# A change to a kernel

A Trainium2 kernel in raw Bass. Each change is traced through the code before it is run; then its result is given, and at the end why.

## The inputs

From the reference program:

~~~python
D_MODEL = 1024
BATCH = 1
SEQ = 1024
DEPTH = 1
CHUNK = 64
RET_HEADS = 8
RET_DQK = 64
RET_DV = 128
SB_HEADS = 8
SB_DH = 64
SB_BLOCK = 128
D_FF = 4 * D_MODEL
ROPE_BASE = 10000.0
EPS = 1e-6
RET_QK = RET_HEADS * RET_DQK
RET_V = RET_HEADS * RET_DV
SB_W = SB_HEADS * SB_DH
IN_SPLITS = (RET_QK, RET_QK, RET_V, RET_V, SB_W, SB_W, SB_W, D_MODEL, D_MODEL)
D_IN = 2 * RET_QK + 2 * RET_V + 3 * SB_W + 2 * D_MODEL
kernel_name = "hybrid_retention_stickbreaking_block"
_drawn_inputs = setup_inputs
def setup_inputs(seed: int = 0) -> dict:
    key = jax.random.key(seed)
    ks = jax.random.split(key, 18)
    nrm = jax.random.normal
    f32 = jnp.float32
    x = nrm(ks[0], (BATCH, SEQ, D_MODEL), f32)
    c = nrm(ks[1], (BATCH, D_MODEL), f32)
    offset = jax.random.randint(ks[2], (BATCH, 1), 0, 256, dtype=jnp.int32) * CHUNK
    positions = (offset + jnp.arange(SEQ, dtype=jnp.int32)[None, :]).astype(jnp.int32)
    ada_w = nrm(ks[3], (DEPTH, D_MODEL, 6 * D_MODEL), f32) * D_MODEL ** -0.5
    ada_b = 0.01 * nrm(ks[4], (DEPTH, 6 * D_MODEL), f32)
    pre_mix_g = 1.0 + 0.02 * nrm(ks[5], (DEPTH, D_MODEL), f32)
    post_mix_g = 1.0 + 0.02 * nrm(ks[6], (DEPTH, D_MODEL), f32)
    pre_ffn_g = 1.0 + 0.02 * nrm(ks[7], (DEPTH, D_MODEL), f32)
    post_ffn_g = 1.0 + 0.02 * nrm(ks[8], (DEPTH, D_MODEL), f32)
    w_in = nrm(ks[9], (DEPTH, D_MODEL, D_IN), f32) * D_MODEL ** -0.5
    ret_gn_g = 1.0 + 0.02 * nrm(ks[10], (DEPTH, RET_V), f32)
    w_ret_branch = nrm(ks[11], (DEPTH, RET_V, D_MODEL), f32) * RET_V ** -0.5
    w_sb_branch = nrm(ks[12], (DEPTH, SB_W, D_MODEL), f32) * SB_W ** -0.5
    w_out = nrm(ks[13], (DEPTH, D_MODEL, D_MODEL), f32) * D_MODEL ** -0.5
    w_ff1 = nrm(ks[14], (DEPTH, D_MODEL, D_FF), f32) * D_MODEL ** -0.5
    w_ff2 = nrm(ks[15], (DEPTH, D_FF, D_MODEL), f32) * D_FF ** -0.5
    return {"x": x, "c": c, "positions": positions, "ada_w": ada_w, "ada_b": ada_b,
            "pre_mix_g": pre_mix_g, "post_mix_g": post_mix_g, "pre_ffn_g": pre_ffn_g,
            "post_ffn_g": post_ffn_g, "w_in": w_in, "ret_gn_g": ret_gn_g,
            "w_ret_branch": w_ret_branch, "w_sb_branch": w_sb_branch, "w_out": w_out,
            "w_ff1": w_ff1, "w_ff2": w_ff2}
def setup_inputs(seed=0):
    import zlib
    import numpy as np
    out = dict(_drawn_inputs(seed))
    spreads = {}
    factors = {'ada_b': 3.199,
     'pre_mix_g': 3.441,
     'post_mix_g': 4.805,
     'pre_ffn_g': 53.121,
     'post_ffn_g': 81.11,
     'ret_gn_g': 60.729}
    for name, (base, spread) in spreads.items():
        noise = np.random.default_rng([zlib.crc32(name.encode()), seed]).standard_normal(out[name].shape)
        drawn = base * np.exp(spread * noise) if base else spread * noise
        out[name] = __import__('jax').numpy.asarray(drawn.astype(out[name].dtype))
    for name, factor in factors.items():
        out[name] = (out[name] * factor).astype(out[name].dtype)
    return out
~~~

## The kernel

This version passes the check below. Parts that the changes do not touch are left out, as marked.

~~~python
import math
from contextlib import ExitStack
import numpy as np
import concourse.bass as bass
from concourse import mybir
P = 128
D = 1024
S = 1024
T = S // P
KC = D // P
HALF = 512
CHUNK = 64
# ... lines 13 to 15 left out
IN_SPLITS = (512, 512, 1024, 1024, 512, 512, 512, D, D)
# ... lines 17 to 49 left out
ADA_V = 8
# ... lines 51 to 57 left out
C_C, C_PREMIX, C_PREFFN, C_ADAB, C_GN = 0, 8, 16, 24, 72
C_KDEC, C_ROW2, C_ROW, C_CHUNK, C_FREQ, C_END = 80, 88, 96, 104, 108, 140
MIX = [(c, slice(0, S)) for c in (4, 5, 6, 7, 0, 1)] + [(c, slice(th * HALF, (th + 1) * HALF)) for th in range(2) for c in (2, 3)]
# ... lines 61 to 65 left out
STICK_TILE = ([("q", 0, 0), ("k", 0, 0)] +
# ... lines 67 to 73 left out
STICK_BESIDE = {
    0: ((2, 0, 8), (3, 0, 8)), 1: ((4, 0, 8), (5, 0, 8)), 2: ((6, 0, 8),), 3: ((7, 0, 8), (8, 0, 8)), 4: ((9, 0, 8),),
    5: ((10, 0, 4),), 6: ((10, 4, 8),), 7: ((11, 0, 8),), 8: ((12, 0, 4),), 9: ((12, 4, 8),), 10: ((13, 0, 8),),
    12: ((14, 0, 5),), 13: ((14, 5, 8), (15, 0, 3)), 14: ((15, 3, 8),), 15: ((16, 0, 4),), 16: ((16, 4, 8),), 17: ((17, 0, 4),),
    18: ((17, 4, 8),), 19: ((18, 0, 8),), 20: ((19, 0, 8),), 21: ((20, 0, 8),), 22: ((21, 0, 8),),
    24: ((22, 0, 5),), 25: ((22, 5, 8), (23, 0, 3)), 26: ((23, 3, 8),), 27: ((24, 0, 8),), 28: ((25, 0, 8),), 29: ((26, 0, 4),),
    30: ((26, 4, 8),), 31: ((27, 0, 8),), 32: ((28, 0, 4),), 33: ((28, 4, 8),), 34: ((29, 0, 8),),
# ... lines 81 to 87 stand in the diff
P1, P4, P6, P5, P7, P3, P2 = range(7)
P_FSLOT = (0, 1, 2, 0, 1, 2, 0)
P_WSLOT = (0, 1, 2, 3, 0, 1, 2)
H_ORDER = ((0, 0), (0, 1), (1, 0), (1, 1), (2, 0), (2, 1), (3, 1), (3, 0))
# ... lines 92 to 106 left out
LAST_T = (4, 5, 6, 7, 0, 1, 2, 3)
SUM_SLOT = tuple((p + 1) % 3 for p in range(8))
# ... lines 109 to 142 left out
        self.eng, self.sem, self.n, self.add = eng, sem, 0, None
# ... lines 144 to 148 left out
        self.add, self.first, self.per = it * per, self.n, per
    def leave(self, turns):
        assert self.n - self.first == self.per, (self.n - self.first, self.per)
        self.n, self.add = self.first + turns * self.per, None
def build_block(nc, x, wstream, ada, ada_rows, smalls, pos, ident, maskd, dprime, adab, postg, out, m1_dram, mods, x2_dram, ops, aops):
# ... lines 154 to 157 left out
    with ctx:
        def sem(name):
            return ctx.enter_context(nc.semaphore(name))
        def sb(name, shape, dt, c=ctx):
            return c.enter_context(nc.sbuf_tensor(name, shape, dt))
# ... lines 163 to 167 left out
        id_f = sb("id_f", [P, P], f32)
        sm = sb("sm", [P, C_END], f32)
        scale2 = sb("scale2", [P, KC], f32)
        shift2 = sb("shift2", [P, KC], f32)
        silu_c = sb("silu_c", [P, KC], f32)
# ... lines 173 to 177 left out
        with ExitStack() as c:
            a_hi = sb("a_hi", [P, KC, S], f32r, c)
            a_lo = sb("a_lo", [P, KC, S], f32r, c)
        with ExitStack() as c:
# ... lines 182 to 188 stand in the diff
            gtg2 = sb("gtg2", [P, D], f32, c)
            hs = sb("hs", [P, 2, HALF], f32, c)
            with ExitStack() as c2:
                f_hi = sb("f_hi", [P, 3, 2, HALF], f32r, c2)
                f_lo = sb("f_lo", [P, 3, 2, HALF], f32r, c2)
            with ExitStack() as c2:
                fs_f = sb("fs_f", [P, 6, D], f32, c2)
        sb("region_a", [P, 2 * KC * S], f32)
        extra = sb("extra", [P, 2, 4, HALF], f32r)
        with ExitStack() as c:
            xs = sb("xs", [P, T, D], f32, c)
            sb("start_gap", [P, 4 * D], f32, c)
            sq = sb("sq", [P, D], f32, c)
# ... lines 202 to 206 left out
            sb("vs_gap", [P, D], f32, c)
            scale1 = sb("scale1", [P, KC], f32, c)
            shift1 = sb("shift1", [P, KC], f32, c)
# ... lines 210 to 265 left out
        def sum_parts(k, n):
            slot, cols = SUM_SLOT[2 * k + n // 2], slice(n % 2 * HALF, (n % 2 + 1) * HALF)
            return f_hi[:, slot, n % 2, :], f_lo[:, slot, n % 2, :], fs_f[:, 3 + slot, cols]
# ... lines 269 to 282 left out
        ps = ctx.enter_context(nc.psum_tensor("ps", [P, 8, HALF], f32))
        pg = ps[:, 0:4, :]
        px = ps[:, 4:8, :]
        o_banks = ps[:, 3:5, 0:RET_DV]
# ... lines 287 to 293 stand in the diff
            return 2 * ((n + 1) % 2) + h
        def a_place(at):
            return m1[:, at, :] if at < 8 else raw[:, at - 8, :]
        def gated(c, th):
# ... lines 298 to 300 left out
        def tile_bank(n):
            return ps[:, n, :] if n < 2 else ps[:, 3, :] if n % 2 == 0 else ps[:, 7, :]
        def z_bank(x, w):
            return ps[:, x % 3, 0:w]
# ... lines 305 to 310 left out
        ada_sum, n1_sc = sem("ada_sum"), sem("n1_sc")
        ada_acc, ada_row_in = sem("ada_acc"), [sem(f"ada_row_in{n}") for n in range(ADA_RING)]
        ada_mm, ada_ev, mods_out = sem("ada_mm"), sem("ada_ev"), sem("mods_out")
        act_own, dve_own = sem("act_own"), sem("dve_own")
        ang_ready, trig_done = sem("ang_ready"), sem("trig_done")
        n1_root, n1_x, n1_tr, n1_split = sem("n1_root"), sem("n1_x"), sem("n1_tr"), sem("n1_split")
        ada_in = [sem(f"ada_in{n}") for n in range(ADA_V + 1)]
# ... lines 318 to 347 left out
        def _(sp):
            def load(src, slot, after):
                if after is not None:
                    sp.wait_ge(*after)
                sp.dma_start(raw[:, slot, :], src).then_inc(raw_full[slot], 16)
            xv = x.rearrange("(t p) d -> p t d", p=P)
# ... lines 354 to 360 stand in the diff
            load(wstream[1, :, :], 1, None)
            x_load(0, 0, 2)
            x_load(1, 2, 4)
            for n in range(ADA_V - 1):
                ada_load(n, 2 * n, 2 * n + 2)
            for n in range(ADA_V - 1, ADA_V + 1):
# ... lines 367 to 370 left out
            def ada_rows_in(lo, hi):
                for m in range(lo, hi):
# ... lines 373 to 547 left out
        def _(pool):
            def piece(n, use, slot, free):
                if free is not None:
                    pool.wait_ge(gemm_done, free)
                for h in range(2):
                    part = slice(h * RAW, (h + 1) * RAW)
# ... lines 554 to 558 left out
            nc.gpsimd.memset(zero[:, :], 0.0).then_inc(zero_set, 1)
            pool.wait_ge(zero_set, 1)
            for n in range(PC_GATE + 2):
                for h in range(2):
# ... lines 563 to 569 stand in the diff
                piece(PC_GATE + j, RAW_GATE // 2 + j + 1, j % 2, TL_GATE + free)
            def ret_sum(out_, in0, in1, op):
                nc.gpsimd.tensor_tensor(out_, in0, in1, op).then_inc(r_wsum, 1)
            def ret_high(n, slot, src):
# ... lines 574 to 764 left out
        def _(pe):
# ... lines 766 to 774 left out
            def piece_T(n, slot, xh, xl, free, bank=lambda j: pg[:, j % 4, :], chunks=KC, cols=256, order=TT, after=None):
                pe.wait_ge(w_split, 4 * n + 4)
                for j, (m, th) in enumerate(order):
                    if free(j) is not None:
                        pe.wait_ge(*free(j))
                    tile(bank(j),
                         lambda k: tuple(w[:, slot, k * cols + m * P:k * cols + (m + 1) * P] for w in (w_hi, w_lo)),
# ... lines 782 to 785 left out
            def piece_N(n, slot, xh, xl, free, chunks=KC, cols=256, after=None, tiles=range(T), bank=lambda t: pg[:, t % 4, 0:256], ready=None):
                pe.wait_ge(w_split, 4 * n + 4)
                for t in tiles:
                    if free(t) is not None:
                        pe.wait_ge(*free(t))
                    tile(bank(t),
                         lambda k: (xh[:, k, t * P:(t + 1) * P], xl[:, k, t * P:(t + 1) * P]),
                         lambda k: tuple(w[:, slot, k * cols:(k + 1) * cols] for w in (w_hi, w_lo)),
# ... lines 794 to 796 left out
            pe.sem_inc(gemm_done, 1)
            pe.wait_ge(masks_in, 32)
            pe.wait_ge(dve_own, 1)
            def x_transposed(u):
# ... lines 801 to 808 stand in the diff
                    last = nc.tensor.transpose(chunk_bank(u)[:, q * P:(q + 1) * P],
                                               x_slot(4 * th + q)[:, c * P:(c + 1) * P], id_f[:, :])
# ... lines 811 to 817 stand in the diff
                v, k = divmod(n, ADA_V)
# ... lines 819 to 839 stand in the diff
                return nc.tensor.matmul(outp, lo, r_hi_, start=False, stop=stop, skip_group_check=skip)
            def scores(U):
                G, k = divmod(U, N_UNITS)
                i, b0, b1, diagonal = UNITS[k]
# ... lines 844 to 848 left out
                hi, lo = qk_hi[G % 2], qk_lo[G % 2]
                for n, (a, b) in enumerate(((hi, hi), (lo, hi), (hi, lo))):
                    for h in range(2):
                        rows_ = slice(64 * h, 64 * h + 64)
                        last = nc.tensor.matmul(z_bank(2 * U + h, w), a[rows_, 0, i * P:(i + 1) * P], b[rows_, 1, b0 * P:b1 * P],
# ... lines 854 to 859 left out
            def weights_transposed(U):
# ... lines 861 to 864 left out
                for n in range(2 * (b1 - b0)):
                    h, b = divmod(n, b1 - b0)
                    for r in range(2):
                        part = slice(64 * r, 64 * r + 64)
# ... lines 869 to 889 left out
            def stick_tile(n, k0=0, k1=KC):
                kind, at, tok = STICK_TILE[n]
                piece = 3 * (at // 2) + 2 * (at % 2) if kind in "qk" else 3 * at + 1 if kind == "v" else PC_GATE
# ... lines 893 to 897 left out
                for k in range(k0, k1):
                    if kind == "v":
                        l, r_ = ((a[:, k, tok * P:(tok + 1) * P] for a in (a_hi, a_lo)), (w[:, slot, k * 256:(k + 1) * 256] for w in (w_hi, w_lo)))
                    else:
                        m, th = ("qk".index(kind), tok) if kind in "qk" else TT[tok]
                        l, r_ = ((w[:, slot, k * 256 + m * P:k * 256 + (m + 1) * P] for w in (w_hi, w_lo)),
                                 (a[:, k, th * HALF:(th + 1) * HALF] for a in (a_hi, a_lo)))
# ... lines 905 to 907 left out
            def gate_tile(j):
# ... lines 909 to 911 left out
                    pe.wait_ge(sg_done, 4 * ALL_UNITS - 4 + 2 * j)
                else:
                    pe.wait_ge(ev_act, EA_GATE + 3)
# ... lines 915 to 925 stand in the diff
                if U == 2:
                    pe.wait_ge(n1_split, 32)
                if U >= 2:
# ... lines 929 to 931 left out
                for n, k0, k1 in STICK_BESIDE.get(U, ()):
                    stick_tile(n, k0, k1)
                    for u in CHUNKS_AFTER.get(n, ()):
                        x_transposed(u)
                if U >= ALL_UNITS - 1:
                    gate_tile(U - ALL_UNITS + 1)
                if U >= 2:
                    times_v(U - 2)
            def ada_row(v):
                pe.wait_ge(ada_acc, 8 * v + 8)
                if v == 3:
                    pe.wait_ge(ada_ev, 2 + 2 * v)
                for hv in range(2):
                    last = nc.tensor.matmul(ada_bank(v, hv), ones[:, 0:1], acc[:, v, hv, :], start=True, stop=True)
                last.then_inc(ada_mm, 1)
            for g in range(GATE_G):
                ea, ev = EA_GATE + 8 * g, EV_GATE + 8 * g
                n = PC_GATE + 3 * g
                if g:
                    piece_T(n, g % 2, a_hi, a_lo, lambda j: (ev_dve, ev - 3 + j))
                    ada_row(1)
                    piece_T(n + 1, 1 - g % 2, a_hi, a_lo, lambda j: (ev_act, ea + j + 1))
# ... lines 954 to 957 left out
                piece_T(n + 2, g % 2, sbt_hi, sbt_lo, lambda j: (ev_act, ea + j + 5) if j < 4 else (ev_dve, ev + j - 3),
                        chunks=4, cols=HALF, order=tuple((m, th) for m in range(4) for th in range(2)))
                ada_row(3 * g)
            def ret_group(g):
                ea, ev = EA_RET + 8 * g, EV_RET + 12 * g
                def qk_transposed(i):
# ... lines 964 to 966 left out
                    for m in range(2):
                        last = nc.tensor.transpose(px[:, i % 2, m * P:(m + 1) * P], qk[:, i, m * P:(m + 1) * P], id_f[:, :])
# ... lines 969 to 972 left out
                def ret_product(n):
# ... lines 974 to 980 left out
                    for t in range(4):
                        if t % 2 == 0 and bank_free(n, t // 2) is not None:
                            pe.wait_ge(*bank_free(n, t // 2))
                        for k in range(4):
                            if o is not None:
                                cols = slice(k * HALF + t * P, k * HALF + (t + 1) * P)
                                left = (sum_hi[:, cols], sum_lo[:, cols])
                            else:
                                cols = slice(part[1] * HALF + t * P, part[1] * HALF + (t + 1) * P)
# ... lines 990 to 1229 left out
        def _(act):
            own = Steps(act, act_own)
            act.dma_start(id_f[:, :], ident[:, :]).then_inc(masks_in, 16)
            act.dma_start(msk_f[:, :], maskd[:, :]).then_inc(masks_in, 16)
            act.wait_ge(smalls_in, 32)
            nc.scalar.activation(silu_c[:, :], sm[:, C_C:C_C + KC], ACT.Sigmoid).then_inc(c_ready, 1)
# ... lines 1236 to 1241 left out
            def square_x(i):
                if i in (0, 2) or i >= 4:
                    act.wait_ge(x_rows_in[i // 2 if i < 4 else i - 2], 16)
                own(nc.scalar.activation(sq[:, :], x_slot(i), ACT.Square, scale=D ** -0.5, accum_out=tiny[:, i:i + 1]))
# ... lines 1246 to 1248 left out
            def scale_x(u):
                c = u % KC
                act.wait_ge(n1_tr, u + 1)
                nc.scalar.activation(chunk_bank(u), chunk_bank(u), ACT.Identity, bias=shift1[:, c:c + 1],
                                     scale=scale1[:, c:c + 1]).then_inc(n1_sc, 1)
            for i in range(4):
                square_x(i)
            root_x(0)
            act.wait_ge(n1_recip, 1)
            for i in range(4):
                nc.scalar.activation(x_slot(i), x_slot(i), ACT.Copy, scale=tiny[:, 24 + i:25 + i]).then_inc(n1_x, 1)
# ... lines 1260 to 1272 stand in the diff
                bank = tile_bank(n)
                act.wait_ge(gemm_done, TL_STICK + n + 1)
                if kind == "v":
                    nc.scalar.activation(vs[:, at, tok, :, :].rearrange("p a d -> p (a d)"), bank[:, 0:256], ACT.Copy).then_inc(ev_act, 1)
# ... lines 1277 to 1279 left out
                else:
                    nc.scalar.activation(qk_hi[at % 2][:, "qk".index(kind), tok * HALF:(tok + 1) * HALF], bank, ACT.Copy,
# ... lines 1282 to 1296 left out
            for u in CHUNKS_AFTER[1]:
                scale_x(u)
            for U in range(ALL_UNITS + 3):
# ... lines 1300 to 1320 left out
                for n, _, k1 in STICK_BESIDE.get(U, ()):
# ... lines 1322 to 1329 left out
                    for u in CHUNKS_AFTER.get(n, ()):
                        scale_x(u)
                if U in SUM_HIGH:
                    sums_high(*SUM_HIGH[U])
# ... lines 1334 to 1343 stand in the diff
                    if g == 0 and j < 4:
                        continue
                    m, th = TT[j % 4]
                    act.wait_ge(gemm_done, TL_GATE + GATE_TILES * g + j + 1)
# ... lines 1348 to 1363 left out
            def ret_copy(dst, bank, done):
                act.wait_ge(gemm_done, done)
                nc.scalar.activation(dst.rearrange("p t n -> p (t n)"), ps[:, bank, :], ACT.Copy).then_inc(ev_act, 1)
            def r_high(g, u):
                th, h = divmod(u, 2)
# ... lines 1369 to 1429 left out
            def a_copy(n, c, th):
                for m in range(4):
                    act.wait_ge(ar_mm, 4 if n == A_P1 else 4 * n + m + 1)
                    nc.scalar.activation(gated(c + m, th), ps[:, A_X[m], :], ACT.Copy).then_inc(ar_copy, 1)
# ... lines 1434 to 1457 left out
            for u, (c, cols) in enumerate(MIX):
                act.wait_ge(gl_mm, 2 + (4 * (u // 2 + 1) if u < 6 else 14 if u < 8 else 16))
                nc.scalar.activation(a_hi[:, c, cols], m1[:, c, cols], ACT.Copy).then_inc(mix_hi, 1)
            act.wait_ge(gemm_done, TL_OUT)
            xv = x.rearrange("(t p) d -> p t d", p=P)
            act.dma_start(gtg1, halves(mods[0:1, :].broadcast_to([P, D]))).then_inc(rows_in, 16)
            act.dma_start(x_hi[:, 0:2, :], halves(adab[2:3, :].broadcast_to([P, D]))).then_inc(rows_in, 16)
            act.dma_start(x_hi[:, 2:4, :], halves(postg[0:1, :].broadcast_to([P, D]))).then_inc(rows_in, 16)
# ... lines 1466 to 1523 left out
            def rows2_loads():
                act.dma_start(gtg2[:, :], mods[3:4, :].broadcast_to([P, D])).then_inc(rows2_in, 16)
                act.dma_start(adab2, adab[5:6, :].broadcast_to([P, D])).then_inc(rows2_in, 16)
                act.dma_start(postg2, postg[1:2, :].broadcast_to([P, D])).then_inc(rows2_in, 16)
# ... lines 1528 to 1540 left out
            def sums_high(k):
                for n, ready in enumerate((5, 6, 6, 8)):
                    hi, _, value = sum_parts(k, n)
                    act.wait_ge(s_val, 12 * k + ready)
                    nc.scalar.activation(hi, value, ACT.Copy).then_inc(s_hi, 1)
# ... lines 1546 to 1703 left out
            for d in range(2):
                cols = slice(d * HALF, (d + 1) * HALF)
# ... lines 1706 to 1711 left out
        def _(dve):
            own = Steps(dve, dve_own)
# ... lines 1714 to 1718 left out
            own(V.memset(uu[:, :, :, HALF:HALF + 1], 1.0))
            dve.wait_ge(smalls_in, 32)
            own(V.tensor_copy(pos_f[:, :], pos_i[:, :]))
            dve.wait_ge(c_ready, 1)
            V.tensor_tensor(silu_c[:, :], silu_c[:, :], sm[:, C_C:C_C + KC], ALU.mult).then_inc(c_ready, 1)
            dve.wait_ge(c_ready, 2)
            for i in range(T):
                last = V.tensor_scalar(ang[:, i, :], sm[:, C_FREQ:C_FREQ + 32], pos_f[:, i:i + 1], None, ALU.mult)
            own(last)
            big = 1.5 * 2.0 ** 23
            own(V.tensor_scalar(angk[:, :, :], ang[:, :, :], 1.0 / (2 * math.pi), big, ALU.mult, ALU.add))
            own(V.tensor_scalar(angk[:, :, :], angk[:, :, :], big, None, ALU.subtract))
            rest = 2 * math.pi
            for bits in (6, 15, 24, 40):
                part = math.floor(rest * 2.0 ** bits) / 2.0 ** bits if bits < 40 else float(np.float32(rest))
                rest -= part
                own(V.scalar_tensor_tensor(ang[:, :, :], angk[:, :, :], -part, ang[:, :, :], ALU.mult, ALU.add))
            pi = float(np.nextafter(np.float32(math.pi), np.float32(0)))
            V.tensor_scalar(ang[:, :, :], ang[:, :, :], pi, -pi, ALU.min, ALU.max).then_inc(ang_ready, 1)
            dve.wait_ge(ang_ready, 1)
            V.scalar_tensor_tensor(angk[:, :, :], ang[:, :, :], -1.0, ang[:, :, :], ALU.mult, ALU.max).then_inc(ang_ready, 1)
            dve.wait_ge(masks_in, 32)
            V.tensor_copy(id_b[:, :], id_f[:, :])
            own(V.tensor_copy(msk_b[:, :], msk_f[:, :]))
# ... lines 1743 to 1748 stand in the diff
                    continue
                v, k = divmod(n, ADA_V)
# ... lines 1751 to 1776 stand in the diff
            for i in range(4, T):
                V.tensor_scalar(x_slot(i), x_slot(i), tiny[:, 24 + i:25 + i], None, ALU.mult).then_inc(n1_x, 1)
            def low(n):
                kind, at, tok = STICK_TILE[n]
                m, cols = "qk".index(kind), slice(tok * HALF, (tok + 1) * HALF)
                dve.wait_ge(ev_act, EA_STICK + n + 1)
                V.scalar_tensor_tensor(qk_lo[at % 2][:, m, cols], tile_bank(n), 1.0 if m else SB_DH ** -0.5,
                                       qk_hi[at % 2][:, m, cols].bitcast(f32), ALU.mult, ALU.subtract).then_inc(qk_low, 1)
            def a_sums(k, start, end):
# ... lines 1786 to 1789 left out
                (h11, l11), (h21, l21), (h12, l12), (h22, l22) = (
                    tuple(a[:, c, th * HALF:(th + 1) * HALF].bitcast(f32) for a in (a_hi, a_lo))
# ... lines 1792 to 1820 left out
            for U in range(ALL_UNITS):
# ... lines 1822 to 1830 left out
                for h in range(2):
                    run = uu[:, slot, h, HALF - w:HALF if diagonal else HALF + 1][:, ::-1]
                    dve.wait_ge(sg_done, 4 * U + 2 * h + 1)
                    V.tensor_tensor_scan(run, run, run, 1.0, ALU.mult, ALU.bypass).then_inc(scan_done, 1)
# ... lines 1835 to 1839 left out
                V.tensor_tensor(sg[:, slot, :, 0:w], sg[:, slot, :, 0:w], uu[:, slot, :, HALF - w + 1:HALF + 1], ALU.mult).then_inc(a_done, 1)
# ... lines 1841 to 1845 left out
                if U == SUM_FIRST[0]:
                    dve.wait_ge(n1_split, 4 * KC)
# ... lines 1848 to 1856 left out
            def ada_step(m):
                v, hv, n = m // 8, m // 4 % 2, m % 4
                sums, slot = acc[:, v, hv, :], m % ADA_RING
# ... lines 1860 to 1873 left out
            for g in range(GATE_G):
                for m in range(12, 28) if g else range(4):
                    ada_step(m)
                for j in range(8):
# ... lines 1878 to 1881 left out
                    V.tensor_tensor(dst, pg[:, j % 4, :], dst, ALU.mult).then_inc(ev_dve, 1)
# ... lines 1883 to 1885 left out
            def ret_group(g, sub, it):
# ... lines 1887 to 1902 left out
                def add_bank(dst, bank, op, n, *after):
# ... lines 1904 to 1906 left out
                    V.tensor_tensor(flat, flat, ps[:, bank, :], op).then_inc(ev_dve, 1)
# ... lines 1908 to 1928 left out
                for i in range(T):
# ... lines 1930 to 1932 left out
                    V.tensor_tensor(st_sb[:, i % 2, :, :], s_banks, dp[:, sub, :, :], ALU.mult).then_inc(st_ready, 1)
                    if i < T - 1:
# ... lines 1935 to 1937 left out
                        else:
# ... lines 1939 to 1941 left out
                            V.scalar_tensor_tensor(state[:, i % 2, :], state[:, (i - 1) % 2, :], sm[:, ds(C_CHUNK + g, 1)], kv_bank,
                                                   ALU.mult, ALU.add).then_inc(state_done, 1)
# ... lines 1944 to 1953 left out
                for h in range(2):
                    V.tensor_scalar(tiny[:, 32 + 8 * h:40 + 8 * h], mv[:, h, :, 1], sm[:, ds(C_ROW2 + 2 * g + h, 1)], EPS,
                                    ALU.mult, ALU.add).then_inc(rvar_ready, 1)
# ... lines 1957 to 1962 left out
                for i in range(T):
                    for h in range(2):
                        part = qk[:, i, h * P:(h + 1) * P]
                        V.tensor_scalar(part, part, mv[:, h, i, 0:1], tiny[:, 64 + 8 * h + i:65 + 8 * h + i],
                                        ALU.subtract, ALU.mult).then_inc(rnorm_done, 1)
                for j in range(4):
                    m, th = TT[j]
                    dve.wait_ge(sig_done, 4 * g + j + 1)
                    V.scalar_tensor_tensor(gT[:, m, th * HALF:(th + 1) * HALF], pg[:, j % 4, :], sm[:, ds(C_GN + 2 * g + m, 1)],
                                           wide[:, j % 2, :], ALU.mult, ALU.mult).then_inc(ev_dve, 1)
                def low(u):
                    th, h = divmod(u, 2)
                    cols = slice(th * HALF, (th + 1) * HALF)
                    dve.wait_ge(r_hi_done, 4 * g + u + 1)
                    hi, lo = (t[:, ds(2 * g + h, 1), cols].rearrange("p a n -> p (a n)") for t in (r_hi, r_lo))
                    V.tensor_tensor(lo, wide[:, u % 2, :], hi.bitcast(f32), ALU.subtract).then_inc(r_lo_done, 1)
                dve.wait_ge(m1_out, 32)
                for u in range(4):
# ... lines 1981 to 1986 left out
                    V.tensor_tensor(wide[:, u % 2, :], px[:, u % 2, :], gT[:, h, th * HALF:(th + 1) * HALF], ALU.mult).then_inc(r_gated, 1)
# ... lines 1988 to 1998 left out
            def a_add(q, m):
# ... lines 2000 to 2004 left out
                V.tensor_tensor(dst, gated(m, 1) if q == 1 else dst, ps[:, A_BANKS[n][m], :], ALU.subtract if q == 2 else ALU.add).then_inc(ar_add, 1)
            def merge(i, after=None):
                g = MERGE_ORDER[i]
                for j in range(4):
                    m, th = TT[j]
                    c, cols = 2 * g + m, slice(th * HALF, (th + 1) * HALF)
                    dve.wait_ge(gemm_done, TL_MERGE + MERGE_TILES * i + j + 1)
                    dve.wait_ge(ar_sig, 4 * A_QUAD.index((c // 4, th)) + c % 4 + 1)
                    V.tensor_tensor(gated(c, th), ps[:, (A_X, A_Z)[i % 2][j], :], gated(c, th), ALU.mult).then_inc(ev_dve, 1)
                    dve.wait_ge(ev_dve, EV_MERGE + 4 * i + j + 1)
                    V.tensor_tensor(m1[:, c, cols], m1[:, c, cols], gated(c, th), ALU.add).then_inc(gl_mm, 1)
                    if after:
                        after(j)
            def split_mixed(lo, hi):
                for u in range(lo, hi):
                    c, cols = MIX[u]
                    dve.wait_ge(mix_hi, u + 1)
                    V.tensor_tensor(a_lo[:, c, cols], m1[:, c, cols], a_hi[:, c, cols].bitcast(f32), ALU.subtract).then_inc(mix_lo, 1)
# ... lines 2023 to 2025 left out
            V.tensor_tensor(shift2[:, :], shift2[:, :], sm[:, C_ADAB + 24:C_ADAB + 32], ALU.add).then_inc(cols_ready, 1)
# ... lines 2027 to 2059 left out
            V.tensor_tensor(gtg1, gtg1, x_hi[:, 2:4, :], ALU.mult).then_inc(gtg_ready, 1)
# ... lines 2061 to 2070 left out
            def norm_x2(t):
# ... lines 2072 to 2076 left out
                V.tensor_scalar(halves(xb[:, t - 4, :]) if t >= 4 else x_tile(t), halves(y[:, t, :]),
                                tiny[:, 40 + t:41 + t], None, ALU.mult).then_inc(n2_x, 1)
            def split_h2(u):
                th, c = divmod(u, KC)
                cols = slice(th * HALF, (th + 1) * HALF)
                dve.wait_ge(n2_sc, u + 1)
                V.tensor_copy(r_hi[:, c, cols], px[:, u % 4, :]).then_inc(n2_split, 1)
                dve.wait_ge(n2_split, 2 * u + 1)
                V.tensor_tensor(r_lo[:, c, cols], px[:, u % 4, :], r_hi[:, c, cols].bitcast(f32), ALU.subtract).then_inc(n2_split, 1)
# ... lines 2086 to 2090 left out
            def second_gate_row():
                dve.wait_ge(rows2_in, 48)
                own(V.tensor_tensor(gtg2[:, :], gtg2[:, :], adab2, ALU.add))
                V.tensor_tensor(gtg2[:, :], gtg2[:, :], postg2, ALU.mult).then_inc(gtg2_ready, 1)
# ... lines 2095 to 2108 left out
            def times_gain(d):
                cols, t = slice(d * HALF, (d + 1) * HALF), LAST_T[-1]
                dve.wait_ge(ff_ev, FF_EVS * (FF_G - 1) + 2 * T - 1 + d)
                V.tensor_tensor(y_gain[:, cols], y[:, t, cols], gtg2[:, cols], ALU.mult).then_inc(fin_gain, 1)
            def finish_last():
# ... lines 2114 to 2117 left out
                for d in range(2):
                    cols = slice(d * HALF, (d + 1) * HALF)
                    V.scalar_tensor_tensor(y[:, t, cols], y_gain[:, cols], tiny[:, 32 + t:33 + t], rl_f[:, t, cols],
                                           ALU.mult, ALU.add).then_inc(fin_ready, 1)
            def operand_sums(k, start=0, end=12):
# ... lines 2123 to 2136 left out
                for n in range(start, end):
# ... lines 2138 to 2155 left out
                    else:
                        hi, lo, value = sum_parts(k, n - 8)
                        dve.wait_ge(s_hi, 4 * k + n - 8 + 1)
                        step(n + 1, lo, value, hi.bitcast(f32), ALU.subtract, 8 if n == 8 else 0)
            def ff_group(g):
# ... lines 2161 to 2165 left out
                def evict(i, t, bank, th, d, op, before):
                    dst = y[:, 4 * th + t, d * HALF:(d + 1) * HALF]
                    dve.wait_ge(gemm_done, tl + 8 + 4 * i + t + 1)
                    if first and before == ev:
                        if op == ALU.subtract:
                            V.tensor_scalar(dst, bank, -1.0, None, ALU.mult).then_inc(ff_ev, 1)
# ... lines 2172 to 2283 left out
            def ff_last(g):
# ... lines 2285 to 2291 left out
                for n in range(16):
# ... lines 2293 to 2295 left out
                    V.tensor_tensor(dst, dst, ps[:, (n + 4) % 8, :], ALU.add).then_inc(ff_ev, 1)
# ... lines 2297 to 2309 left out
def weight_pieces(w_in, w_ret, w_sb, w_out, w_ff1, w_ff2):
    at = dict(zip(("qr", "kr", "vr", "gr", "qs", "ks", "vs", "ar", "as"), np.cumsum((0,) + IN_SPLITS[:-1])))
# ... lines 2312 to 2316 left out
    ps = []
# ... lines 2318 to 2343 left out
    w = np.stack(ps).reshape(PIECES, P, 2, RAW).transpose(0, 2, 1, 3)
    return np.ascontiguousarray(w.reshape(2 * PIECES, P, RAW))
def decay_tables():
    lg = np.log1p(-(2.0 ** (-5.0 - np.arange(RET_HEADS))))
    n = np.arange(P)
    row = np.exp((n[:, None] + 1) * lg[None, :])
    same = n[:, None] // CHUNK == n[None, :] // CHUNK
    causal = n[None, :] >= n[:, None]
    d = np.where(same, np.abs(n[:, None] - n[None, :]), n[None, :] - n[:, None])
    dp = np.where(same | causal, 1.0, 0.0)[None] * np.exp((d[None] - (n[None, None, :] + 1)) * lg[:, None, None])
    dp = (dp * RET_DK ** -0.5).reshape(RET_G, 2, P, P).transpose(0, 2, 1, 3)
    kdec = np.exp((P - 1.0 - n)[:, None] * lg[None, :]) * RET_DK ** -0.5
    chunk = np.exp(P * lg)[2 * np.arange(RET_G)[None, :] + (n[:, None] // 64)]
    f = lambda a: np.ascontiguousarray(a, dtype=np.float32)
    return f(dp), f(kdec), f(row ** 2), f(row), f(chunk)
def kernel(x, c, positions, ada_w, ada_b, pre_mix_g, post_mix_g, pre_ffn_g, post_ffn_g,
# ... lines 2360 to 2362 left out
    A = lambda a: np.asarray(a)
    cols = lambda v: np.asarray(v).reshape(-1, P).T
    dp, kdec, row2, row, chunk = decay_tables()
    freq = np.broadcast_to((10000.0 ** (-np.arange(0, RET_DK, 2) / RET_DK)).astype(np.float32)[None], (P, 32))
    ab = A(ada_b)[0].reshape(6, D)
    smalls = np.concatenate([cols(A(c)[0]), cols(A(pre_mix_g)[0]), cols(A(pre_ffn_g)[0])] + [cols(ab[v]) for v in range(6)]
                            + [cols(A(ret_gn_g)[0]), kdec, row2, row, chunk, freq], axis=1)
    aw = A(ada_w)[0].reshape(KC, P, 6, D).transpose(2, 0, 1, 3)
    n = np.arange(P)
# ... lines 2372 to 2378 stand in the diff
        "pos": A(positions)[0].reshape(T, P).T,
        "ident": np.eye(P, dtype=np.float32),
        "maskd": np.where(n[None, :] < n[:, None], 0.0, -1e30).astype(np.float32),
        "dprime": dp,
        "adab": ab,
        "postg": np.stack([A(post_mix_g)[0], A(post_ffn_g)[0]]),
    }
    ins = {k: np.ascontiguousarray(v) for k, v in ins.items()}
    nc = bacc.Bacc("TRN2", target_bir_lowering=False, num_devices=1, dynamic_dma_scratch_size=256)
    args = [nc.dram_tensor(k, v.shape, mybir.dt.from_np(v.dtype), kind="ExternalInput").ap() for k, v in ins.items()]
    args.append(nc.dram_tensor("out", (S, D), mybir.dt.float32, kind="ExternalOutput").ap())
    for name, shape in (("m1_dram", (P, KC, S)), ("mods", (4, D)), ("x2_dram", (P, T, D)), ("ops", (7, P, 2, 4, HALF)),
# ... lines 2391 to 2394 left out
    return r.results[0]["out"].reshape(1, S, D)
~~~

## The check

Each version is built for the chip and then run in the instruction-level simulator with its race detector on. The run must end, and the outputs must be finite and agree with the reference within bounds. A version can fail by a data race, a semaphore race, a deadlock, NaN or inf, wrong values, a read of memory that it has not written, or a refusal by the build. The simulator fills memory that was never written with NaN and refuses most reads of bytes that still belong to an earlier tile.

## Change 1, to the kernel above

~~~diff
--- before.py
+++ after.py
@@ -81,7 +81,8 @@
     36: ((30, 0, 5),), 37: ((30, 5, 8), (31, 0, 3)), 38: ((31, 3, 8),), 39: ((32, 0, 4),), 40: ((32, 4, 8),), 41: ((33, 0, 4),),
     42: ((33, 4, 8),), 43: ((34, 0, 4),), 44: ((34, 4, 8),), 45: ((35, 0, 4),), 46: ((35, 4, 8),)}
 CHUNKS_AFTER = {1: (8, 9, 10), 2: (11, 12, 13), 3: (14, 15)}
-ADA_PE = (2, 10)
+ADA_PE = (2, 10, 12, 14)
+ADA_SUMS = (7, 12)
 ADA_RING = 3
 ADA_ORDER = (1, 0, 2, 4, 3, 5)
 TT = ((0, 0), (1, 0), (0, 1), (1, 1))
@@ -182,7 +183,7 @@
             ah_f = sb("ah_f", [P, KC, S], f32, c)
             al_f = sb("al_f", [P, KC, S], f32, c)
         with ExitStack() as c:
-            ada_s = sb("ada_s", [P, 2 * ADA_V, D], f32, c)
+            ada_s = sb("ada_s", [P, 2 * ADA_V + 4, D], f32, c)
         with ExitStack() as c:
             hid = sb("hid", [P, 4, S], f32, c)
             w2 = sb("w2", [P, 4, RAW], f32, c)
@@ -287,7 +288,9 @@
         s_banks = ps[:, 5:7, 0:P]
         kv_bank = ps[:, 7, 0:2 * RET_DV]
         def chunk_bank(u):
-            return ps[:, 2 + u % 6 if u < 8 else 4 + (u - 8) % 3, :]
+            return ps[:, 2 + u % 4 if u < 8 else 4 + (u - 8) % 3, :]
+        def ada_at(n):
+            return n if n < ADA_V else n + 4
         def x_slot(i):
             return xs[:, (i + 4) % T, :]
         def a_slot(n, h):
@@ -354,7 +357,7 @@
             def x_load(n, lo, hi):
                 sp.dma_start(xs[:, (lo + 4) % T:(hi + 3) % T + 1, :], xv[:, lo:hi, :]).then_inc(x_rows_in[n], 16)
             def ada_load(n, lo, hi):
-                sp.dma_start(ada_s[:, lo:hi, :], ada[lo:hi, :, :].rearrange("k p n -> p k n")).then_inc(ada_in[n], 16)
+                sp.dma_start(ada_s[:, ada_at(lo):ada_at(lo) + hi - lo, :], ada[lo:hi, :, :].rearrange("k p n -> p k n")).then_inc(ada_in[n], 16)
             sp.dma_start(sm[:, :], smalls[:, :]).then_inc(smalls_in, 16)
             sp.dma_start(pos_i[:, :], pos[:, :]).then_inc(smalls_in, 16)
             load(wstream[0, :, :], 0, None)
@@ -563,7 +566,7 @@
                     part = slice(h * RAW, (h + 1) * RAW)
                     pool.wait_ge(stick_whi, 2 * n + h + 1)
                     if n == 1 and h == 0:
-                        pool.wait_ge(ada_ev, 2)
+                        pool.wait_ge(ada_ev, 4)
                     nc.gpsimd.tensor_tensor(w_lo[:, n % 2, part], raw[:, h, :], w_hi[:, n % 2, part].bitcast(f32),
                                             ALU.subtract).then_inc(w_split, 2)
             for j, free in ((2, 4), (3, 8), (4, 16), (5, 20)):
@@ -801,8 +804,8 @@
                 th, c = divmod(u, KC)
                 if u in (0, 8):
                     pe.wait_ge(n1_x, 4 * (th + 1))
-                if u in (6, 7):
-                    pe.wait_ge(n1_split, 2 * (u - 5))
+                if 4 <= u < KC:
+                    pe.wait_ge(n1_split, 2 * (u - 3))
                 if u >= 11:
                     pe.wait_ge(n1_split, 2 * (u - 2))
                 for q in range(4):
@@ -811,7 +814,8 @@
                 last.then_inc(n1_tr, 1)
             def ada_columns(v, rows_, vector, start, stop):
                 for c in range(KC):
-                    last = nc.tensor.matmul(ps[:, 0, v * KC + c:v * KC + c + 1], rows_[:, c * P:(c + 1) * P], vector,
+                    at = KC * (c // 4) + 4 * v + c % 4
+                    last = nc.tensor.matmul(ps[:, 7, at:at + 1], rows_[:, c * P:(c + 1) * P], vector,
                                             start=(start and c == 0), stop=stop, skip_group_check=True)
                 return last
             def ada_slice(n):
@@ -819,21 +823,19 @@
                 if n == 2:
                     pe.wait_ge(c_ready, 2)
                 pe.wait_ge(ada_in[n // 2 if n < 15 else 8], 16)
-                return ada_columns(v, ada_s[:, n, :], silu_c[:, k:k + 1], n == 2, False)
+                return ada_columns(v, ada_s[:, ada_at(n), :], silu_c[:, k:k + 1], n == 2, False)
             def ada_summed(v):
-                pe.wait_ge(ada_sum, 7 if v == 0 else 14)
+                pe.wait_ge(ada_sum, ADA_SUMS[v])
                 return ada_columns(v, sg[:, v, :, :].rearrange("p h n -> p (h n)"), ones[:, 0:1], False, True)
-            ada_slice(2)
-            for u in range(6):
-                x_transposed(u)
             def keep_busy(n):
                 for q in range(n):
-                    nc.tensor.transpose(ps[:, 1, q % 4 * P:(q % 4 + 1) * P], x_slot(q % 4)[:, 0:P], id_f[:, :])
-            ada_summed(0)
-            ada_slice(10)
-            keep_busy(36)
-            ada_summed(1).then_inc(ada_mm, 1)
-            keep_busy(12)
+                    nc.tensor.transpose(ps[:, 6, q % 4 * P:(q % 4 + 1) * P], x_slot(q % 4)[:, 0:P], id_f[:, :])
+            ada_slice(2)
+            for u in range(4):
+                x_transposed(u)
+            keep_busy(16)
+            ada_summed(0).then_inc(ada_mm, 1)
+            keep_busy(24)
             def passes(outp, hi, lo, r_hi_, r_lo_, start, stop, skip=False):
                 nc.tensor.matmul(outp, hi, r_hi_, start=start, stop=False, skip_group_check=skip)
                 nc.tensor.matmul(outp, hi, r_lo_, start=False, stop=False, skip_group_check=skip)
@@ -915,11 +917,16 @@
                 tile(pg[:, j, :], lambda k: tuple(w[:, 1, k * 256 + m * P:k * 256 + (m + 1) * P] for w in (w_hi, w_lo)),
                      lambda k: tuple(a[:, k, th * HALF:(th + 1) * HALF] for a in (a_hi, a_lo)), KC)
             for k in range(KC):
+                if k == 4:
+                    for n in ADA_PE[1:]:
+                        ada_slice(n)
+                    ada_summed(1).then_inc(ada_mm, 1)
+                    keep_busy(12)
                 pe.wait_ge(n1_split, 2 * (k + 1))
                 stick_tile(0, k, k + 1)
                 stick_tile(1, k, k + 1)
-                if k < 2:
-                    x_transposed(6 + k)
+                if k < 4:
+                    x_transposed(4 + k)
             for u in CHUNKS_AFTER[1]:
                 x_transposed(u)
             for U in range(ALL_UNITS + 2):
@@ -1260,13 +1267,15 @@
             act.wait_ge(ang_ready, 2)
             nc.scalar.activation(sinT[:, :, :], ang[:, :, :], ACT.Sin).then_inc(trig_done, 1)
             nc.scalar.activation(cosT[:, :, :], angk[:, :, :], ACT.Sin, bias=tiny[:, 90:91], scale=-1.0).then_inc(trig_done, 1)
+            act.wait_ge(ada_ev, 2)
+            for u in range(4):
+                scale_x(u)
             piece_high(1, 0)
             piece_high(1, 1)
-            act.wait_ge(ada_ev, 2)
-            for u in range(KC):
+            act.wait_ge(ada_ev, 4)
+            for u in range(4, KC):
                 scale_x(u)
-                if 2 <= u < 6:
-                    square_x(u + 2)
+                square_x(u)
             root_x(1)
             def high(n):
                 kind, at, tok = STICK_TILE[n]
@@ -1334,10 +1343,10 @@
                 if U in SUM_STORE:
                     sums_store(*SUM_STORE[U])
             def row_out(v):
-                act.wait_ge(ada_mm, 1 + v + 1)
+                act.wait_ge(ada_mm, 2 + v + 1)
                 for hv in range(2):
                     nc.scalar.activation(acc[0:1, v, hv, :], ada_bank(v, hv), ACT.Copy).then_inc(ada_ev, 1)
-                act.wait_ge(ada_ev, 2 + 2 * v + 2)
+                act.wait_ge(ada_ev, 4 + 2 * v + 2)
                 act.dma_start(mods[v:v + 1, :], acc[0:1, v, :, :].rearrange("p a n -> p (a n)")).then_inc(mods_out, 16)
             for g in range(GATE_G):
                 for j in range(8):
@@ -1743,6 +1752,19 @@
             def recip_x(th):
                 dve.wait_ge(n1_root, th + 1)
                 V.reciprocal(tiny[:, 24 + 4 * th:28 + 4 * th], tiny[:, 16 + 4 * th:20 + 4 * th]).then_inc(n1_recip, 1)
+            def split_x(u):
+                th, c = divmod(u, KC)
+                cols = slice(th * HALF, (th + 1) * HALF)
+                dve.wait_ge(n1_sc, u + 1)
+                V.tensor_copy(a_hi[:, c, cols], chunk_bank(u)).then_inc(n1_split, 1)
+                dve.wait_ge(n1_split, 2 * u + 1)
+                V.tensor_tensor(a_lo[:, c, cols], chunk_bank(u), a_hi[:, c, cols].bitcast(f32), ALU.subtract).then_inc(n1_split, 1)
+            def modulation(v):
+                cs = slice(4 * v, 4 * v + 4)
+                dve.wait_ge(ada_mm, v + 1)
+                own(V.tensor_tensor(scale1[:, cs], ps[:, 7, 4 * v:4 * v + 4], sm[:, C_ADAB + 8 + 4 * v:C_ADAB + 12 + 4 * v], ALU.add))
+                V.scalar_tensor_tensor(scale1[:, cs], scale1[:, cs], 1.0, sm[:, C_PREMIX + 4 * v:C_PREMIX + 4 * v + 4], ALU.add, ALU.mult).then_inc(ada_ev, 1)
+                V.tensor_tensor(shift1[:, cs], ps[:, 7, KC + 4 * v:KC + 4 * v + 4], sm[:, C_ADAB + 4 * v:C_ADAB + 4 * v + 4], ALU.add).then_inc(ada_ev, 1)
             done = 0
             for n in range(2 * ADA_V):
                 if n in ADA_PE:
@@ -1751,26 +1773,21 @@
                 sums = sg[:, v, :, :].rearrange("p h n -> p (h n)")
                 dve.wait_ge(ada_in[n // 2 if n < 15 else 8], 16)
                 if k == 0:
-                    last = V.tensor_scalar(sums, ada_s[:, n, :], silu_c[:, k:k + 1], None, ALU.mult)
+                    last = V.tensor_scalar(sums, ada_s[:, ada_at(n), :], silu_c[:, k:k + 1], None, ALU.mult)
                 else:
                     dve.wait_ge(ada_sum, done)
-                    last = V.scalar_tensor_tensor(sums, ada_s[:, n, :], silu_c[:, k:k + 1], sums, ALU.mult, ALU.add)
+                    last = V.scalar_tensor_tensor(sums, ada_s[:, ada_at(n), :], silu_c[:, k:k + 1], sums, ALU.mult, ALU.add)
                 last.then_inc(ada_sum, 1)
                 done += 1
                 if n == 1:
                     recip_x(0)
-            dve.wait_ge(ada_mm, 1)
-            own(V.tensor_tensor(scale1[:, :], ps[:, 0, 0:KC], sm[:, C_ADAB + 8:C_ADAB + 16], ALU.add))
-            V.scalar_tensor_tensor(scale1[:, :], scale1[:, :], 1.0, sm[:, C_PREMIX:C_PREMIX + KC], ALU.add, ALU.mult).then_inc(ada_ev, 1)
-            V.tensor_tensor(shift1[:, :], ps[:, 0, KC:2 * KC], sm[:, C_ADAB:C_ADAB + 8], ALU.add).then_inc(ada_ev, 1)
-            def split_x(u):
-                th, c = divmod(u, KC)
-                cols = slice(th * HALF, (th + 1) * HALF)
-                dve.wait_ge(n1_sc, u + 1)
-                V.tensor_copy(a_hi[:, c, cols], chunk_bank(u)).then_inc(n1_split, 1)
-                dve.wait_ge(n1_split, 2 * u + 1)
-                V.tensor_tensor(a_lo[:, c, cols], chunk_bank(u), a_hi[:, c, cols].bitcast(f32), ALU.subtract).then_inc(n1_split, 1)
-            for u in range(KC):
+                if n == ADA_V:
+                    modulation(0)
+                if n == ADA_V + 1:
+                    for u in range(4):
+                        split_x(u)
+            modulation(1)
+            for u in range(4, KC):
                 split_x(u)
             recip_x(1)
             dve.wait_ge(n1_recip, 2)
@@ -2372,7 +2389,7 @@
     ins = {
         "x": A(x)[0],
         "wstream": weight_pieces(*(A(w)[0] for w in (w_in, w_ret_branch, w_sb_branch, w_out, w_ff1, w_ff2))),
-        "ada": np.concatenate([aw[v] for v in ADA_ORDER[:2]]),
+        "ada": np.concatenate([np.concatenate([aw[v][:, :, h * HALF:(h + 1) * HALF] for v in ADA_ORDER[:2]], axis=2) for h in range(2)]),
         "ada_rows": np.concatenate([aw[v][:, :, h * HALF:(h + 1) * HALF].reshape(4, 2, P, HALF).transpose(0, 2, 1, 3).reshape(4, P, RAW)
                                     for v in ADA_ORDER[2:] for h in range(2)]),
         "smalls": smalls,
~~~

### Trace

1. Hunks in order.
   - `ADA_PE` gains 12 and 14, and `ADA_SUMS = (7, 12)` is new.
   - `ada_s` grows from 16 to 20 rows of D.
   - `chunk_bank` for u<8 becomes banks 2..5, and `ada_at` is new. `ada_load` places rows through it.
   - Pool's wait before piece 1 becomes `ada_ev` 4.
   - `x_transposed` waits for u=4..7.
   - `ada_columns` moves to bank 7 with new columns, `keep_busy` moves to bank 6, and `ada_mm` now gets two early increments.
   - The k loop gains the second half's work at k==4 and issues transposes 4..7.
   - ACT's order of `scale_x`, `piece_high` and `square_x` changes, and the bases in `row_out` become 2 and 4.
   - DVE gets `modulation(v)`, with `split_x(0..3)` placed inside the sum loop.
   - The host `ada` array is repacked.

2. Host layout against columns. Rows 0..7 hold [scale 0:512 | shift 0:512], and rows 8..15 hold the upper halves. `at = KC * (c // 4) + 4 * v + c % 4` gives v=0: 0..3 and 8..11; v=1: 4..7 and 12..15. `modulation` reads `4 * v` for scale and `KC + 4 * v` for shift. The `sm` slices are C_ADAB+8+4v (vector 1, scale), C_ADAB+4v and C_PREMIX+4v. The values match.

3. Accumulation in bank 7. Only n=2, c=0 has start; the Trainium skill's PSUM page says this clears the bits of the whole bank on the written quadrants, so every later column overwrites once and then adds. Does another start hit bank 7 before `ada_summed(1)`? Tiles 0 and 1 use banks 0 and 1, chunks use 2..5, and `keep_busy` uses 6. None does. The first other user is tile 3 (`ps[:, 7, :]`), after the k loop.

4. Sum counts. DVE handles n=0,1,3..7 (7 sums), then 8,9,11,13,15 (12 in all). `ADA_SUMS` agrees. The hooks at n==8 and n==9 are not skipped, because neither is in `ADA_PE`. `ada_in` indices for 10, 12, 14 are 5, 6, 7, each within the nine semaphores.

5. SBUF. `ada_s` is 20*4096 = 81920 bytes. `region_a` is 65536 and `extra` is 2*4*512*4 = 16384, together 81920, so it ends where `xs` starts. Rows 0..7 occupy a_hi's chunks, and rows 8..15 land at 12..19. `split_x(0..3)` writes a_hi rows 0..3 and a_lo rows 8..11, the gap. Row 2 is read by PE before `ada_mm` 1. `split_x(4..7)` writes a_hi rows 4..7 and a_lo rows 12..15; row 14 (n=10) is read by PE before `ada_mm` 2, which `modulation(1)` awaits. Rows 16..19 lie in `extra`, whose early users are not printed.

6. Can PE write bank 7 while DVE reads it? `modulation(0)` reads after `ada_mm` 1. PE returns to bank 7 at k==4, having passed `n1_split` 8 at k=3. Those increments follow `n1_sc`, which follows `act.wait_ge(ada_ev, 2)`, posted by the finished reads. Tile 3 comes after `n1_split` 16, hence after `ada_ev` 4. Closed.

7. Chunk bank reuse. u=4 reuses bank 2 and waits 2 (chunk 0 split); u=7 reuses bank 5 and waits 8. u=8 reuses bank 4 (chunk 6) and u=9 bank 5 (chunk 7), after k=7's wait for 16. u=10 takes bank 6, last written by PE itself. u=11 waits 18, so chunk 8 has left bank 4. These hold.

8. Deadlock? PE reaches k==4 using piece 0 only (`4 * n + 4` with n=0). Pool holds piece 1 until `ada_ev` 4, which needs `ada_mm` 2 from k==4, which needs splits 0..3 and 12 sums. DVE performs splits 0..3 at n==9, fed by ACT's `scale_x(0..3)`, now before `piece_high(1, ·)`. DVE then finishes the sums and waits for `ada_mm` 2. ACT waits for `ada_ev` 4, then scales 4..7 and squares x 4..7. Piece 0's high part is in left-out lines. No printed cycle exists.

9. `own` is used twice instead of once on DVE. The printed cross-engine wait, `pe.wait_ge(dve_own, 1)`, is met by an earlier step. Scale1 columns 4..7 are disjoint from those ACT reads for chunks 0..3.

10. Shifted semaphore bases. `ada_mm` starts the rows at 2 and `row_out` waits `2 + v + 1`, correct. `ada_ev` starts them at 4 and `row_out` waits `4 + 2 * v + 2`, correct. Which other printed waits use it? Pool's is updated. PE's `ada_row` is not in the diff: `if v == 3: pe.wait_ge(ada_ev, 2 + 2 * v)`, value 8.

11. Counts at that wait. Before: 2 + 2*3 = 8 meant rows 0, 1 and 2 copied out of their PSUM banks. After: 4 from the modulation plus 2 per row, so 8 is reached when rows 0 and 1 are out. Row 2's two reads by ACT bring it to 10. PE may therefore issue `ada_row(3)` with ACT still reading `ada_bank(2, hv)`.

12. Does that matter? `ada_bank` is in left-out lines. If row 3 takes row 1's banks, 8 is still enough; if it takes row 2's, nothing printed orders the write. `piece_T(n + 2, ...)` waits on `ev_act` and `ev_dve`, which would cover row 2 only if `row_out(2)` precedes those evictions, a place not printed. That a wait exists for v==3 alone, with the value of exactly "row v-1 out", suggests it was needed for row 2's banks. Such an overlap would be a PE write against an ACT read of one bank, which the Trainium skill's PSUM page names a collision; ACT's queue order does not restrain PE.

13. Weighing. The startup restructuring (bank 7, gap rows, interleaved splits) closes. The remaining fault is the stale threshold in `ada_row`, weakened by two increments when both neighbouring constants moved. The forecast is a data race on the row banks, with the bank map unseen; if the banks alternate, the version passes, the riskiest new access then being a_lo's gap rows, closed by `ada_at`.

Verdict before the run: it fails with a data race (chance of passing: 42 in 100).

### Result

The version failed with a data race.

~~~text
PsumBankConflict: PSUM bank conflict (core 0): PE WRITE(ps) and the earlier Activation READ(ps) both use PSUM bank 4, partitions 0-31, and nothing orders them: the earlier instruction is Activation instruction #411 and engine PE is only synchronized with Activation instructions through #410.
Prior Instruction I-10978 : ACT Activation wait:S[ada_mm]>=5 out=[dt.float32@acc_set+2048:[[4096, 1], [1, 512]]] in=[dt.float32@ps_set+2048:[[4096, 1], [1, 512]], 0, 1, 0] func=ActivationFunctionType.Copy  update:S[ada_ev]++1
Current Instruction I-4300 :  PE Matmult wait:S[ada_ev]>=8 out=[dt.float32@ps_set+2048:[[4096, 1], [1, 512]]] in=[dt.float32@acc_set+3072:[[4096, 128], [1, 512]], dt.float32@ones_set:[[1, 128], [1, 1]]] start_tensor_calc=True stop_tensor_calc=True tile_size=(128, 32) tile_position=(0, 0) 
~~~

## Trying a fix

Steps 10 to 12 found this. ACT's read waits for `ada_mm` 5, so it is `row_out(2)`; PE's matmul waits for `ada_ev` 8 and is `ada_row(3)`. Both use bank 4, the overlap left open in step 12. The wait needs base 4.

~~~diff
--- before.py
+++ after.py
@@ -948,5 +948,5 @@
                 pe.wait_ge(ada_acc, 8 * v + 8)
                 if v == 3:
-                    pe.wait_ge(ada_ev, 2 + 2 * v)
+                    pe.wait_ge(ada_ev, 4 + 2 * v)
                 for hv in range(2):
                     last = nc.tensor.matmul(ada_bank(v, hv), ones[:, 0:1], acc[:, v, hv, :], start=True, stop=True)
~~~

For `v == 3` the wait becomes 10: four increments from `modulation` and two from each of rows 0, 1 and 2, so both of row 2's reads precede PE's write. This is the event the old 8 stood for before the change, so no new cycle is likely. A left-out wait on `ada_ev` or `ada_mm` with the old base, or a later fault that this one hid, remains possible; the printed ones agree. Chance of passing: 87 in 100.

The patched version passed the check.

The run confirms that the rebased wait removes the reported conflict and that no later fault showed in the simulator; the patched version was not run on a chip. The patch cures the fault: PE again waits until row 2's copies are done, as before the change. It gives up no part of the change, only an overlap that was unsafe. The left-out waits that the forecast feared caused no failure in this run.

## Why change 1 failed

The Trainium skill's PSUM page gives the rule: a TensorE write and a ScalarE read of one bank and quadrant at the same time collide. Before the change the start posted two increments, so PE's wait covered every earlier row's copies. A run on a chip could end with the error `PSUM_COLLISION` and a wrong row 2. An early matmul would also overwrite the first half of the row before ACT copies it (not run).

The trace in hindsight. The forecast was right, and steps 10 to 12 decided it. Step 12 rested on left-out lines, the map of `ada_bank` and the place of `row_out(2)`, and inferred the shared bank from the lone wait at v == 3. The result settles what it needed: the first halves of rows 2 and 3 share a bank, and nothing else orders the write after the read. The doubts of step 5 on the early users of `extra` and of step 8 on piece 0's high part are answered by the patched version's pass in the simulator.

To carry over. When a change adds increments to a semaphore that later phases count from a fixed base, find every wait on it on every engine, those outside the diff included, and recompute which event each threshold now means.
